# A change to a kernel

A Trainium2 kernel in Tile. Each change is traced through the code before it is run; then its result is given, and at the end why.

## The inputs

From the reference program:

~~~python
D_MODEL = 1024
BATCH = 1
SEQ = 256
DEPTH = 2
HGRN_HEADS = 8
HGRN_EXPAND = 128
HGRN_VDIM = 128
HGRN_KEY_WIDTH = HGRN_HEADS * HGRN_EXPAND
HGRN_VAL_WIDTH = HGRN_HEADS * HGRN_VDIM
HGRN_SCALE = HGRN_EXPAND ** -0.5
CHUNK = 64
F_MIN = 1e-6
CONV_CH = D_MODEL
CONV_K = 3
D_FF = 2816
N_EXPERTS = 8
TOP_K = 2
EPS = 1e-6
N_DENSE = (DEPTH + 1) // 2
N_MOE = DEPTH // 2
IN_SPLITS = (HGRN_KEY_WIDTH, HGRN_KEY_WIDTH, HGRN_VAL_WIDTH, HGRN_VAL_WIDTH,
             CONV_CH, CONV_CH, CONV_CH, D_MODEL, D_MODEL)
IN_WIDTH = sum(IN_SPLITS)
kernel_name = "hgrn2_shortconv_gated_merge_moe"
_drawn_inputs = setup_inputs
def setup_inputs(seed: int = 0) -> dict:
    key = jax.random.key(seed)
    ks = jax.random.split(key, 20)
    nrm = lambda k, shape, fan_in: jax.random.normal(k, shape, jnp.float32) * (fan_in ** -0.5)
    gain = lambda k, shape: 1.0 + 0.05 * jax.random.normal(k, shape, jnp.float32)
    return {
        "x": jax.random.normal(ks[0], (BATCH, SEQ, D_MODEL), jnp.float32),
        "w_in": nrm(ks[1], (DEPTH, D_MODEL, IN_WIDTH), D_MODEL),
        "lower_bounds": 0.1 * jax.random.normal(ks[2], (DEPTH, HGRN_KEY_WIDTH), jnp.float32),
        "hgrn_norm_w": gain(ks[3], (DEPTH, HGRN_VDIM)),
        "conv_w": nrm(ks[4], (DEPTH, CONV_K, CONV_CH), CONV_K),
        "w_proj_hgrn": nrm(ks[5], (DEPTH, HGRN_VAL_WIDTH, D_MODEL), HGRN_VAL_WIDTH),
        "w_proj_conv": nrm(ks[6], (DEPTH, CONV_CH, D_MODEL), CONV_CH),
        "w_out": nrm(ks[7], (DEPTH, D_MODEL, D_MODEL), D_MODEL),
        "norm_mix": gain(ks[8], (DEPTH, D_MODEL)),
        "norm_ffn": gain(ks[9], (DEPTH, D_MODEL)),
        "dense_w1": nrm(ks[10], (N_DENSE, D_MODEL, D_FF), D_MODEL),
        "dense_w3": nrm(ks[11], (N_DENSE, D_MODEL, D_FF), D_MODEL),
        "dense_w2": nrm(ks[12], (N_DENSE, D_FF, D_MODEL), D_FF),
        "router_w": nrm(ks[13], (N_MOE, D_MODEL, N_EXPERTS), D_MODEL),
        "expert_w1": nrm(ks[14], (N_MOE, N_EXPERTS, D_MODEL, D_FF), D_MODEL),
        "expert_w3": nrm(ks[15], (N_MOE, N_EXPERTS, D_MODEL, D_FF), D_MODEL),
        "expert_w2": nrm(ks[16], (N_MOE, N_EXPERTS, D_FF, D_MODEL), D_FF),
        "final_norm": gain(ks[17], (D_MODEL,)),
    }
def setup_inputs(seed=0):
    import zlib
    import numpy as np
    out = dict(_drawn_inputs(seed))
    spreads = {}
    factors = {'lower_bounds': 4.987}
    for name, (base, spread) in spreads.items():
        noise = np.random.default_rng([zlib.crc32(name.encode()), seed]).standard_normal(out[name].shape)
        drawn = base * np.exp(spread * noise) if base else spread * noise
        out[name] = __import__('jax').numpy.asarray(drawn.astype(out[name].dtype))
    for name, factor in factors.items():
        out[name] = (out[name] * factor).astype(out[name].dtype)
    return out
~~~

## The kernel

This version passes the check below. Parts that the changes do not touch are left out, as marked.

~~~python
from collections import deque
from contextlib import ExitStack, nullcontext
import concourse.bass as bass
import concourse.tile as tile
from concourse import mybir
from concourse._compat import with_exitstack
from concourse.masks import make_identity
F32 = mybir.dt.float32
F32R = mybir.dt.float32r
I32 = mybir.dt.int32
AF = mybir.ActivationFunctionType
ALU = mybir.AluOpType
AX = mybir.AxisListType
D = 1024
KT = D // 128
S = 256
TT = S // 128
H = 8
NL = 2
FF = 2816
NE = 8
EPS = 1e-6
# ... lines 23 to 28 stand in the diff
                 dense_w2, router_w, expert_w1, expert_w3, expert_w2, final_norm, out):
    nc = tc.nc
    PS = bass.MemoryType.PSUM
    consts = ctx.enter_context(tc.tile_pool(name="consts", bufs=1))
    raws = ctx.enter_context(tc.tile_pool(name="raws", bufs=4))
    his = ctx.enter_context(tc.tile_pool(name="his", bufs=3))
    los = ctx.enter_context(tc.tile_pool(name="los", bufs=2))
    big = ctx.enter_context(tc.tile_pool(name="big", bufs=1))
    small = ctx.enter_context(tc.tile_pool(name="small", bufs=2))
    psum = ctx.enter_context(tc.tile_pool(name="psum", bufs=2, space=PS))
    def bc_row(ap1d, n):
        return bass.AP(tensor=ap1d.tensor, offset=ap1d.offset, ap=[[0, 128], [1, n]])
    def split(src, hi, lo):
        nc.scalar.activation(hi, src, AF.Copy)
        nc.vector.tensor_tensor(lo, src, hi.bitcast(F32), op=ALU.subtract)
    ring = {"raw": deque([None] * 4), "lo": deque([None]), "fine": 0, "order": []}
    def more(*tags):
        ring["raw"].extend(tags)
    def less(*tags):
        for tag in tags:
            if tag in ring["raw"]:
                ring["raw"].remove(tag)
    def from_ring(kind, pool, shape, dt):
        tag = ring[kind][0]
        ring[kind].rotate(-1)
        if tag is None:
            return pool.tile(shape, dt, tag=kind, name="w" + kind)
        return big.tile(shape, dt, tag=tag, name="w" + kind)
    def wload(src2d, k0, nk, c0, ncol):
        ap = src2d[k0 * 128:(k0 + nk) * 128, c0:c0 + ncol].rearrange("(k p) c -> p k c", p=128)
        r = from_ring("raw", raws, [128, nk, ncol], F32)
        nc.sync.dma_start(r, ap)
        hi = his.tile([128, nk, ncol], F32R, tag="hi", name="whi")
        lo = from_ring("lo", los, [128, nk, ncol], F32R)
        order = ring["order"].pop(0) if ring["order"] else (None, None)
        step = 512 if ring["fine"] else nk * ncol
        ring["fine"] = max(ring["fine"] - 1, 0)
        rf, hf, lf = (a.rearrange("p k c -> p (k c)") for a in (r, hi, lo))
        for k in range(0, nk * ncol, step):
            ks = slice(k, k + step)
            with behind(order[0]):
                nc.scalar.activation(hf[:, ks], rf[:, ks], AF.Copy)
# ... lines 71 to 76 stand in the diff
        return [(None, None), (None, None), (None, d), (a, d)]
    beside = []
    def tick():
        while beside:
            try:
                next(beside[0])
                return
            except StopIteration:
                beside.pop(0)
    def flush(left=0):
        while len(beside) > left:
            tick()
    def mm_cols(src2d, c0, ncol, hh, hl, after={}):
        nct = ncol // 128
        ps = psum.tile([128, nct, S], F32, tag="mm", name="psb")
        nh = (KT * ncol + 2047) // 2048
        per = KT // nh
        for half in range(nh):
            wh, wl = wload(src2d, half * per, per, c0, ncol)
            for k in range(per):
                kt = half * per + k
                for ct in range(nct):
                    cs = slice(ct * 128, ct * 128 + 128)
                    first = kt == 0 and ct % 2 == 0
                    last = kt == KT - 1
                    o = ps[:, ct, :]
                    nc.tensor.matmul(o, wh[:, k, cs], hh[:, kt, :], start=first, stop=False,
                                     skip_group_check=True)
                    nc.tensor.matmul(o, wh[:, k, cs], hl[:, kt, :], start=False, stop=False,
                                     skip_group_check=True)
                    nc.tensor.matmul(o, wl[:, k, cs], hh[:, kt, :], start=False, stop=last,
                                     skip_group_check=True)
                for step in after.get(kt, ()):
                    step()
            tick()
        return ps
    def mm_toks(src2d, c0, hh, hl, after={}):
        ps = psum.tile([128, TT, 512], F32, tag="mm", name="psa")
        for half in range(2):
            wh, wl = wload(src2d, half * 4, 4, c0, 512)
            for k in range(4):
                kt = half * 4 + k
                for t in range(TT):
                    ts = slice(t * 128, t * 128 + 128)
                    o = ps[:, t, :]
                    nc.tensor.matmul(o, hh[:, kt, ts], wh[:, k, :], start=kt == 0, stop=False)
                    nc.tensor.matmul(o, hh[:, kt, ts], wl[:, k, :], start=False, stop=False)
                    nc.tensor.matmul(o, hl[:, kt, ts], wh[:, k, :], start=False, stop=kt == KT - 1)
                for step in after.get(kt, ()):
                    step()
            tick()
        return ps
    xt = consts.tile([128, TT, D], F32, name="xt")
    xsrc = x[0].rearrange("(t p) d -> p t d", p=128)
    prow = [consts.tile([n, 128], F32, name="prow") for n in (16, 80)]
    MIX, FFN_, CONV, LB, PEND = 0, 16, 32, 80, 96
    nc.scalar.dma_start(prow[0], norm_mix.rearrange("l (c p) -> (l c) p", p=128))
    nc.sync.dma_start(xt[:, 0, :], xsrc[:, 0, :])
    nc.sync.dma_start(xt[:, 1, :], xsrc[:, 1, :])
# ... lines 136 to 138 left out
    ident = consts.tile([128, 128], F32, name="ident")
    make_identity(nc, ident)
    mhalf = consts.tile([128, 2 * H], F32, name="mhalf")
    nc.vector.memset(mhalf, -0.5)
    msq = consts.tile([128, 2, TT], F32, name="msq")
    rstd = consts.tile([128, TT], F32, name="rstd")
    def square(t, dh, tag="st11"):
        cs = slice(dh * 512, dh * 512 + 512)
        nc.scalar.activation(big.tile([128, 512], F32, tag=tag, name="junk"), xt[:, t, cs], AF.Square, scale=1.0 / 32,
                             accum_out=msq[:, dh, t:t + 1])
    def make_rstd(ts=slice(0, TT)):
        r = rstd[:, ts]
        nc.vector.scalar_tensor_tensor(r, msq[:, 0, ts], EPS, msq[:, 1, ts], op0=ALU.add, op1=ALU.add)
        nc.gpsimd.tensor_tensor(r, r, mhalf[:, ts], op=ALU.pow)
    def big8(tag, shape, dt=F32):
        return big.tile(shape, dt, tag=tag, name=tag)
    pcol = consts.tile([128, PEND], F32, name="pcol")
    def params(i, c0, n):
        pcp = psum.tile([128, 512], F32, tag="mm", name="pcp")
        nc.tensor.transpose(pcp[:, 0:n], prow[i], ident[0:n, 0:n])
        nc.vector.tensor_copy(pcol[:, c0:c0 + n], pcp[:, 0:n])
    params(0, MIX, 16)
    def to_cols(src, tags):
        hh, hl = (big8(tag, [128, KT, S], F32R) for tag in tags)
        for j in range(KT // 2):
            ps = transposed(src, j)
            split(ps, hh[:, 2 * j:2 * j + 2, :], hl[:, 2 * j:2 * j + 2, :])
        return hh, hl
    def transposed(src, j):
        ps = psum.tile([128, 2, S], F32, tag="so"[j % 2], name="pst")
        for i in range(2):
            kt = 2 * j + i
            for t in range(TT):
                nc.tensor.transpose(ps[:, i, t * 128:t * 128 + 128], src[:, t, kt * 128:kt * 128 + 128], ident)
        return ps
    def scaled_split(src, wcol, hi, lo):
        nc.scalar.activation(hi, src, AF.Copy, scale=wcol)
        return nc.vector.scalar_tensor_tensor(lo, src, wcol, hi.bitcast(F32), op0=ALU.mult, op1=ALU.subtract)
    cur = {}
    def cols(w, half):
        if half == 0:
            cur["x"] = [big8(tag, [128, KT, S], F32R) for tag in ("hlA", "hlB")]
        hh, hl = cur["x"]
        for j in range(half * 2, half * 2 + 2):
            ps = transposed(xt, j)
            for i in range(2):
                kt = 2 * j + i
                scaled_split(ps[:, i, :], pcol[:, w + kt:w + kt + 1], hh[:, kt, :], hl[:, kt, :])
    rbc = consts.tile([128, S], F32, name="rbc")
    def make_rbc():
        make_rstd()
        dg = big.tile([128, S], F32, tag="st00", name="dg")
        for t in range(TT):
            nc.vector.tensor_scalar(dg[:, t * 128:t * 128 + 128], ident, rstd[:, t:t + 1], None, op0=ALU.mult)
        ps = psum.tile([128, S], F32, tag="o", name="prb")
        nc.tensor.matmul(ps, ones, dg, start=True, stop=True)
        nc.vector.tensor_copy(rbc, ps)
    def by_rbc(out, src):
        n = src.shape[1]
        return nc.vector.tensor_tensor(out, src, rbc[:, None, :].to_broadcast([128, n, S]), op=ALU.mult)
    ones = consts.tile([128, 128], F32, name="ones")
    nc.gpsimd.memset(ones, 1.0)
    cols(MIX, 0)
    cols(MIX, 1)
    lb = consts.tile([128, NL, H], F32, name="lb")
    om = consts.tile([128, NL, H], F32, name="om")
    def bounds():
        l0, l1 = pcol[:, LB:LB + 8], pcol[:, LB + 8:PEND]
        sm = consts.tile([128, 6, H], F32, name="sm")
        mx, e0, e1, sinv, s0, s1 = (sm[:, i, :] for i in range(6))
# ... lines 209 to 214 left out
        nc.vector.tensor_tensor(s0, e0, sinv, op=ALU.mult)
# ... lines 216 to 226 left out
    nc.gpsimd.affine_select(out=up, in_=up, pattern=[[1, 128]], compare_op=ALU.is_ge, fill=0.0,
                            base=-1, channel_multiplier=-1)
    iota = consts.tile([128, 128], F32, name="iota")
    nc.gpsimd.iota(iota, pattern=[[1, 128]], base=0, channel_multiplier=0,
                   allow_small_or_imprecise_dtypes=True)
# ... lines 232 to 249 left out
    def scores(fc, kk, qq, st):
        mul = lambda o, a, b: nc.vector.tensor_tensor(o, a, b, op=ALU.mult)
        rc = big8("bu", [128, 2, 1024])
        for g in range(2):
# ... lines 254 to 267 left out
            for t in range(TT):
                ts = slice(t * 128, t * 128 + 128)
                ps = psum.tile([128, 4, 128], F32, tag="s", name="psd")
                for i in range(4):
                    nc.tensor.matmul(ps[:, i, :], kk[g][:, i, ts], qq[g][:, i, ts], start=i == 0, stop=True,
                                     skip_group_check=True)
# ... lines 274 to 281 left out
            for m in levels:
                nb = 64 // m
                for t in range(TT):
# ... lines 285 to 287 left out
                    if m >= 32:
                        for b in range(nb):
                            rows = slice(2 * m * b, 2 * m * b + m)
                            for i in range(4):
                                nc.tensor.matmul(ps[rows, i, b, :], kk[g][:, i, t * 128 + 2 * m * b:t * 128 + 2 * m * b + m],
                                                 qv[:, i, b, m:2 * m], start=i == 0, stop=True,
                                                 skip_group_check=True)
                            nc.scalar.activation(sv[rows, :, b, m:2 * m], ps[rows, :, b, :], AF.Copy)
                        continue
                    for i in range(4):
                        nc.tensor.matmul(ps[:, i], kk[g][:, i, t * 128:t * 128 + 128],
                                         qv[:, i, :, m:2 * m], start=i == 0, stop=True,
                                         skip_group_check=True)
# ... lines 301 to 345 left out
    moe_ps, last = {}, {}
# ... lines 347 to 361 left out
        hc = big.tile([128, 4, 128], F32, tag=("st02", "st12")[t], name="hc")
        moe_ps["hc", t, half] = hc
        ps = psum.tile([128, 4, 128], F32, tag="s", name="pst")
# ... lines 365 to 369 left out
        for kt in range(half * 4, half * 4 + 4):
# ... lines 371 to 373 left out
        xw, hh, hl = (moe_ps[n] for n in ("xw", "hh", "hl"))
        cs = slice(half * 512, half * 512 + 512)
# ... lines 376 to 378 left out
        xw, hh, hl = (moe_ps[n] for n in ("xw", "hh", "hl"))
        cs = slice(half * 512, half * 512 + 512)
# ... lines 381 to 394 left out
        sel, posm, pp = (moe_ps[n][:, t] for n in ("sel", "posm", "pp"))
# ... lines 396 to 398 left out
        nc.vector.scalar_tensor_tensor(posm, pp, 1.0, sel, op0=ALU.add, op1=ALU.mult)
    def mixer(l):
        wi = w_in[l]
        hh, hl = cur["x"]
        ring["fine"] = 4
        def first():
# ... lines 405 to 414 left out
        fc, kk, qq = ([a[:, g] for g in range(2)] for a in (fall, kall, qall))
# ... lines 416 to 432 left out
        st = [[big.tile([128, 4, 128], F32, tag=f"st{g}{p}", name="st") for p in range(3)]
# ... lines 434 to 462 left out
        bu = big8("bu", [128, KT, S])
# ... lines 464 to 491 left out
        for g in range(2):
            ps = mm_cols(w_proj_conv[l], g * 512, 512, ych, ycl)
            gs = slice(g * 4, g * 4 + 4)
            nc.vector.tensor_tensor(sg[8][:, gs, :], sg[8][:, gs, :], ps, op=ALU.mult)
            if g == 0:
                flush()
                oh, ol = to_cols(on, ("hlA", "hlB"))
                if l % 2 == 1:
                    more("v", "tokA")
                    ring["lo"] = deque([None, None, "tokB"])
        mh, ml = (big8(tag, [128, KT, S], F32R) for tag in ("hlC", "hlD"))
        for g in range(2):
            ps = mm_cols(w_proj_hgrn[l], g * 512, 512, oh, ol)
            for i in range(2):
                gs = slice(g * 4 + i * 2, g * 4 + i * 2 + 2)
                nc.vector.tensor_tensor(sg[7][:, gs, :], sg[7][:, gs, :], ps[:, i * 2:i * 2 + 2, :], op=ALU.mult)
                nc.vector.tensor_tensor(sg[7][:, gs, :], sg[7][:, gs, :], sg[8][:, gs, :], op=ALU.add)
                split(sg[7][:, gs, :], mh[:, gs, :], ml[:, gs, :])
        if l % 2 == 1:
            more("sg8")
            route_start(l)
        for g in range(2):
            def done(t, src):
                cs = slice(g * 512, g * 512 + 512)
                nc.vector.tensor_tensor(xt[:, t, cs], xt[:, t, cs], src, op=ALU.add)
                if l % 2 == 1 and t == g == 1:
                    last["cols"] = route_cols(1, 1)
                    with behind(last["cols"]):
                        route_rows(1, 1)
                with behind(last.get("cols")):
                    square(t, g)
# ... lines 523 to 527 left out
            if l % 2 == 0:
                ps = mm_toks(w_out[l], 512, mh, ml, {3: [lambda: cols(FFN_ + 8 * l, 0)]})
# ... lines 530 to 532 left out
            psg = [psum.tile([128, 512], F32, tag="mm", name="psa") for _ in range(TT)]
            parts = [wload(w_out[l], 0, 4, 512, 512)]
            parts.append(wload(w_out[l], 4, 4, 512, 512))
            for t in range(TT):
                for kt in range(KT):
                    wh, wl = (a[:, kt % 4, :] for a in parts[kt // 4])
                    ts = slice(t * 128, t * 128 + 128)
                    o = psg[t]
                    nc.tensor.matmul(o, mh[:, kt, ts], wh, start=kt == 0, stop=False)
                    nc.tensor.matmul(o, mh[:, kt, ts], wl, start=False, stop=False)
                    nc.tensor.matmul(o, ml[:, kt, ts], wh, start=False, stop=kt == KT - 1)
                    for step, *args in PLAN.get(t * KT + kt, ()):
# ... lines 545 to 555 left out
    def dense(l):
        hh, hl = cur["x"]
        ring["fine"] = 4
        enter = {1: [lambda: cols(FFN_ + 8 * l, 1)], 5: [make_rbc]}
        j = l // 2
        pend = None
        ys = []
        def load(c0, n, d0, dn):
            return wload(dense_w2[j], c0 // 128, n // 128, d0, dn)
        def down(c0, n, ah, al, w, dh, cs):
            nt = n // 128
            for k in range(nt):
                for t in range(TT):
                    ts = slice(t * 128, t * 128 + 128)
                    o, wh, wl = ys[t * 2 + dh], w[0][:, k, cs], w[1][:, k, cs]
                    last = c0 + n == FF and k == nt - 1
                    nc.tensor.matmul(o, ah[:, k, ts], wh, start=c0 == 0 and k == 0, stop=False)
                    nc.tensor.matmul(o, ah[:, k, ts], wl, start=False, stop=False)
                    nc.tensor.matmul(o, al[:, k, ts], wh, start=False, stop=last)
        lo_, hi_ = slice(0, 512), slice(512, 1024)
        for ci, (c0, n) in enumerate(FCH):
            nt = n // 128
            pa = mm_cols(dense_w1[j], c0, n, hh, hl, enter if ci == 0 else {})
            sa = big8(("fc", "kk")[ci % 2], [128, nt, S])
            by_rbc(sa, pa)
            nc.scalar.activation(sa, sa, AF.Silu)
            pb = mm_cols(dense_w3[j], c0, n, hh, hl)
            nc.vector.tensor_tensor(sa, sa, pb, op=ALU.mult)
            ah = big8(("qq", "v")[ci % 2], [128, nt, S], F32R)
            al = big8(("bu", "sg7")[ci % 2], [128, nt, S], F32R)
            split(sa, ah, al)
            if ci == 0:
                ys = [psum.tile([128, 512], F32, tag="o" if i < 2 else "s", name="y") for i in range(4)]
            elif c0 + n < FF:
                for dh in range(2):
                    down(*pend, load(*pend[:2], dh * 512, 512), dh, lo_)
            else:
                def add(dh):
                    cs = (lo_, hi_)[dh]
                    for t in range(TT):
                        nc.vector.scalar_tensor_tensor(xt[:, t, cs], ys[t * 2 + dh], rstd[:, t:t + 1], xt[:, t, cs],
                                                       op0=ALU.mult, op1=ALU.add)
                    for t in range(TT):
                        square(t, dh)
                w0 = load(*pend[:2], 0, 512)
                w = load(c0, n, 0, 1024)
                down(*pend, w0, 0, lo_)
                down(c0, n, ah, al, w, 0, lo_)
                add(0)
                ring["lo"] = deque(["tokB"])
                w1 = load(*pend[:2], 512, 512)
                ring["lo"] = deque([None])
                down(*pend, w1, 1, lo_)
                cols(MIX + 8 * (l + 1), 0)
                down(c0, n, ah, al, w, 1, hi_)
                add(1)
            pend = (c0, n, ah, al)
    def finish():
        fin = big8("bu", [128, TT, D])
        osrc = out[0].rearrange("(t p) d -> p t d", p=128)
        for t in range(TT):
            make_rstd(slice(t, t + 1))
        for t in range(TT):
            for dh in range(2):
                cs = slice(dh * 512, dh * 512 + 512)
                nc.vector.scalar_tensor_tensor(fin[:, t, cs], xt[:, t, cs], rstd[:, t:t + 1], wbf[:, cs],
                                               op0=ALU.mult, op1=ALU.mult)
# ... lines 623 to 644 stand in the diff
                nc.vector.tensor_tensor(tmp, lg, s, op=ALU.mult)
                nc.vector.tensor_reduce(top[:, i, :], tmp, axis=AX.X, op=ALU.add)
            nc.vector.tensor_tensor(mx2, top[:, 0, :], top[:, 1, :], op=ALU.max)
            for i in range(2):
                nc.vector.tensor_tensor(top[:, i, :], top[:, i, :], mx2, op=ALU.subtract)
            nc.scalar.activation(top, top, AF.Exp)
            nc.vector.tensor_tensor(mx2, top[:, 0, :], top[:, 1, :], op=ALU.add)
            nc.vector.reciprocal(mx2, mx2)
            for i in range(2):
                nc.vector.tensor_tensor(top[:, i, :], top[:, i, :], mx2, op=ALU.mult)
            for t in range(TT):
                nc.vector.tensor_scalar(gates[:, t, :], s1[:, t, :], top[:, 0, t:t + 1], None, op0=ALU.mult)
                nc.vector.scalar_tensor_tensor(gates[:, t, :], s2[:, t, :], top[:, 1, t:t + 1], gates[:, t, :],
                                               op0=ALU.mult, op1=ALU.add)
        def late():
            nc.vector.tensor_scalar(s1, rank, 0.0, None, op0=ALU.is_equal)
            nc.vector.tensor_scalar(s2, rank, 1.0, None, op0=ALU.is_equal)
            make_gates()
            for t in range(TT):
# ... lines 664 to 857 stand in the diff
            dense(l)
        else:
            moe(l)
_INS = ['x', 'w_in', 'lower_bounds', 'hgrn_norm_w', 'conv_w', 'w_proj_hgrn', 'w_proj_conv', 'w_out',
        'norm_mix', 'norm_ffn', 'dense_w1', 'dense_w3', 'dense_w2', 'router_w', 'expert_w1',
        'expert_w3', 'expert_w2', 'final_norm']
_OUTS = [((1, 256, 1024), 'float32')]
def kernel(**inputs):
    import numpy as _np
    import concourse.bacc as _bacc
    import concourse.tile as _tile
    from concourse import mybir as _mybir
    from concourse.bass_utils import run_bass_kernel_spmd as _run
    nc = _bacc.Bacc("TRN2", target_bir_lowering=False, num_devices=1)
    arrays, args = {}, []
    for name in _INS:
        a = _np.ascontiguousarray(inputs[name])
        arrays[f"in_{name}_dram"] = a
        args.append(nc.dram_tensor(f"in_{name}_dram", a.shape, _mybir.dt.from_np(a.dtype), kind="ExternalInput").ap())
    for i, (shape, dtype) in enumerate(_OUTS):
        dt = _mybir.dt.from_np(_np.dtype(dtype))
        args.append(nc.dram_tensor(f"out_{i}_dram", shape, dt, kind="ExternalOutput").ap())
    with _tile.TileContext(nc) as tc:
        trunk_kernel(tc, *args)
    r = _run(nc, [arrays], core_ids=[0])
    got = tuple(r.results[0][f"out_{i}_dram"] for i in range(len(_OUTS)))
    return got[0]
~~~

## The check

Each version is built for the chip and then run in the instruction-level simulator with its race detector on. The run must end, and the outputs must be finite and agree with the reference within bounds. A version can fail by a data race, a semaphore race, a deadlock, NaN or inf, wrong values, a read of memory that it has not written, or a refusal by the build. The simulator fills memory that was never written with NaN and refuses most reads of bytes that still belong to an earlier tile. Tile gives a tile its slot at its first write; tiles of one tag take their slots in the order in which the code first writes them, while other ready work may be reordered; a deadlock over slots is found when the kernel is built.

## Change 1, to the kernel above

~~~diff
--- before.py
+++ after.py
@@ -23,6 +23,8 @@
 F_MIN = 1e-6
 QSCALE = 128 ** -0.5
 FCH = [(c, min(512, FF - c)) for c in range(0, FF, 512)]
+ECH = [(0, 1024), (1024, 1024), (2048, 768)]
+CAP = 96
 @with_exitstack
 def trunk_kernel(ctx: ExitStack, tc: tile.TileContext, x, w_in, lower_bounds, hgrn_norm_w, conv_w,
                  w_proj_hgrn, w_proj_conv, w_out, norm_mix, norm_ffn, dense_w1, dense_w3,
@@ -71,6 +73,10 @@
             with behind(order[1]):
                 nc.vector.tensor_tensor(lf[:, ks], rf[:, ks], hf[:, ks].bitcast(F32), op=ALU.subtract)
         return hi, lo
+    def wraw(src2d, k0, nk, c0, ncol):
+        r = from_ring("raw", raws, [128, nk, ncol], F32)
+        nc.sync.dma_start(r, src2d[k0 * 128:(k0 + nk) * 128, c0:c0 + ncol].rearrange("(k p) c -> p k c", p=128))
+        return r
     def behind(ins):
         return nullcontext() if ins is None else tc.issue_after(ins.ins)
     def ORDER(a, d):
@@ -623,22 +629,21 @@
                 nc.sync.dma_start(osrc[:, t, cs], fin[:, t, cs])
     def moe(l):
         j = l // 2
-        ring["fine"] = 4
         make_rstd()
-        less("bu", "kk")
-        more("hlC", "hlD")
+        rstdb = big.tile([128, TT, 128], F32, tag="st10", name="rstdb")
+        for t in range(TT):
+            nc.scalar.activation(rstdb[:, t, :], ones, AF.Copy, scale=rstd[:, t:t + 1])
+        less("kk")
+        more("kk", "tokB")
         hh, hl, lg, rank, sel, posm, pp = (moe_ps[n] for n in ("hh", "hl", "lg", "rank", "sel", "posm", "pp"))
         s1 = consts.tile([128, TT, NE], F32, name="sel1")
         s2 = consts.tile([128, TT, NE], F32, name="sel2")
-        rg = consts.tile([128, TT, NE, 2], F32, name="rg")
-        sc = consts.tile([128, NE, 2], F32, name="sc")
-        nc.vector.tensor_copy(rg[:, :, :, 0], rstd[:, :, None].to_broadcast([128, TT, NE]))
+        gates = consts.tile([128, TT, NE], F32, name="gates")
         cnt = consts.tile([128, 1], F32, name="cnt")
         cnti = consts.tile([128, 1], I32, name="cnti")
         tmp = consts.tile([128, TT, NE], F32, name="rtmp")
         top = consts.tile([128, 2, TT], F32, name="top")
         mx2 = consts.tile([128, TT], F32, name="mx2")
-        gates = rg[:, :, :, 1]
         def make_gates():
             nc.vector.tensor_tensor(lg, lg, rstd[:, :, None].to_broadcast([128, TT, NE]), op=ALU.mult)
             for i, s in enumerate((s1, s2)):
@@ -664,194 +669,193 @@
                 nc.tensor.matmul(pp[:, 2, :], ones, sel[:, t, :], start=False, stop=t == 1, skip_group_check=True)
             nc.vector.tensor_reduce(cnt, pp[:, 2, :], axis=AX.X, op=ALU.max)
             nc.vector.tensor_copy(cnti, cnt)
+        PW = CAP + NE * CAP + 64
+        P2 = big8("sg7", [128, TT, PW], F32R)
+        P = [P2[:, t] for t in range(TT)]
+        nc.gpsimd.memset(P2[:, :, 0:CAP].bitcast(F32), 0.0)
+        nc.gpsimd.memset(P2[:, :, CAP + NE * CAP:PW].bitcast(F32), 0.0)
+        PT2 = big8("hlC", [128, 2, 4, S], F32R)
+        nc.gpsimd.memset(PT2.bitcast(F32), 0.0)
         def slots(base):
-            P2 = big8("sg7", [128, TT, NE, 128], F32R)
-            P = [P2[:, t] for t in range(TT)]
             def hot(e2, ts=range(TT)):
                 for t in ts:
                     for e in (2 * e2, 2 * e2 + 1):
-                        d = nc.vector.tensor_scalar(P[t][:, e, :], iota, float(base + 1), posm[:, t, e:e + 1],
-                                                    op0=ALU.add, op1=ALU.is_equal)
+                        d = nc.vector.tensor_scalar(P[t][:, CAP + CAP * e:2 * CAP + CAP * e], iota[:, 0:CAP], float(base + 1),
+                                                    posm[:, t, e:e + 1], op0=ALU.add, op1=ALU.is_equal)
                 return d
-            def hot_t():
-                PT = big8("v", [128, NE, S], F32R)
-                for e2 in range(NE // 2):
-                    ps = psum.tile([128, 2, S], F32, tag="s", name="ppt")
-                    for i in range(2):
-                        for t in range(TT):
-                            nc.tensor.transpose(ps[:, i, t * 128:t * 128 + 128],
-                                                P[t][:, 2 * e2 + i, :].bitcast(F32), ident)
-                    nc.scalar.activation(PT[:, 2 * e2:2 * e2 + 2, :], ps, AF.Copy)
-                if base == 0:
-                    by_slot(0, slice(1, 2))
-                return PT
+            def turn_hot(e):
+                PT = PT2[:, e % 2]
+                for t in range(TT):
+                    ps = psum.tile([128, 4, 128], F32, tag="s", name="ppt")
+                    for w, c0 in enumerate([CAP + CAP * e] + [CAP * e + 32 * g for g in range(3)]):
+                        nc.tensor.transpose(ps[:, w, :], P[t][:, c0:c0 + 128].bitcast(F32), ident)
+                    ts = slice(t * 128, t * 128 + 128)
+                    nc.scalar.activation(PT[0:CAP, 0, ts], ps[0:CAP, 0, :], AF.Copy)
+                    nc.vector.tensor_copy(PT[CAP:128, 1:4, ts], ps[CAP:128, 1:4, :])
             def gather(e2, first=False):
-                xh = big8(("bu", "fc")[e2 % 2], [128, KT, 256], F32R)
-                xl = big8(("kk", "qq")[e2 % 2], [128, KT, 256], F32R)
-                def prod(pg, jj, part, t):
+                xf = big8(("bu", "hlD")[e2 % 2], [128, KT, 2 * CAP])
+                pc = slice(CAP + 2 * CAP * e2, CAP + 2 * CAP * e2 + 256)
+                def prod(pg, jj, t):
                     for i in range(2):
                         dsl = slice((2 * jj + i) * 128, (2 * jj + i) * 128 + 128)
-                        last["prod"] = nc.tensor.matmul(pg[:, i, :], part[:, t, dsl], P[t][:, 2 * e2:2 * e2 + 2, :],
-                                                        start=t == 0 and i == 0, stop=t == 1,
-                                                        skip_group_check=True)
-                def take(pg, jj, part):
-                    js = slice(2 * jj, 2 * jj + 2)
-                    if part is hh:
-                        nc.scalar.activation(xh[:, js, :], pg, AF.Copy)
-                    elif jj == 1:
-                        nc.scalar.activation(xl[:, js, :], pg, AF.Copy)
-                    else:
-                        last["gather"] = nc.vector.tensor_copy(xl[:, js, :], pg)
+                        for part in (hh, hl):
+                            last["prod"] = nc.tensor.matmul(pg[:, i, :], part[:, t, dsl], P[t][:, pc],
+                                                            start=t == 0 and i == 0 and part is hh,
+                                                            stop=t == 1 and part is hl, skip_group_check=True)
+                def factors():
+                    pr = psum.tile([128, 2 * CAP], F32, tag="s", name="pr")
+                    rb = big.tile([128, 2 * CAP], F32, tag="st00", name="rb")
+                    for t in range(TT):
+                        nc.tensor.matmul(pr, rstdb[:, t, :], P[t][:, pc.start:pc.start + 2 * CAP].bitcast(F32),
+                                         start=t == 0, stop=t == 1)
+                    nc.scalar.activation(rb, pr, AF.Copy)
+                    return rb
+                def take(pg, jj, rb):
+                    last["gather"] = nc.vector.tensor_tensor(xf[:, 2 * jj:2 * jj + 2, :], pg[:, :, 0:2 * CAP],
+                                                             rb[:, None, :].to_broadcast([128, 2, 2 * CAP]), op=ALU.mult)
                 if first:
                     hot(e2, [0])
-                    pgs = {}
+                    pgs = []
                     for jj in range(KT // 2):
-                        if jj < 2:
+                        if jj % 2 == 0:
                             both = psum.tile([128, 2, 2, 256], F32, tag="mm", name="pg")
-                        for pi, part in enumerate((hh, hl)):
-                            if jj < 2:
-                                pgs[jj, pi] = both[:, pi]
-                            elif jj == 2:
-                                pgs[jj, pi] = psum.tile([128, 2, 256], F32, tag="s", name="pg")
-                            if jj < 3:
-                                prod(pgs[jj, pi], jj, part, 0)
+                        pgs.append(both[:, jj % 2])
+                        prod(pgs[jj], jj, 0)
                     route_slots(1)
                     last["hot"] = hot(e2, [1])
+                    rb = factors()
                     for jj in range(KT // 2):
-                        for pi, part in enumerate((hh, hl)):
-                            if jj == 3:
-                                pgs[jj, pi] = psum.tile([128, 2, 256], F32, tag="os"[pi], name="pg")
-                                prod(pgs[jj, pi], jj, part, 0)
-                            prod(pgs[jj, pi], jj, part, 1)
-                            take(pgs[jj, pi], jj, part)
+                        prod(pgs[jj], jj, 1)
+                        take(pgs[jj], jj, rb)
                 else:
+                    rb = factors()
                     for jj in range(KT // 2):
-                        for part in (hh, hl):
-                            pg = psum.tile([128, 2, 256], F32, tag="s", name="pg")
-                            for t in range(TT):
-                                prod(pg, jj, part, t)
-                            take(pg, jj, part)
-                by_slot(e2, slice(0, 1 if first else 2))
-                return xh, xl
-            def by_slot(e2, which):
-                pr = psum.tile([128, 2, 2], F32, tag="s", name="pr")
-                for i in range(2):
+                        pg = psum.tile([128, 2, 256], F32, tag="s", name="pg")
+                        for t in range(TT):
+                            prod(pg, jj, t)
+                        take(pg, jj, rb)
+                return xf
+            def lanes(out, by_lane, w, n, start, stop, rounds=range(3)):
+                for g in rounds:
+                    for lane in range(4):
+                        c0 = n * (g if lane < 3 else 3)
+                        nc.tensor.matmul(out(g)[32 * lane:32 * lane + 32, 0:n], by_lane(g if lane == 3 else lane, lane),
+                                         w[:, c0:c0 + n], start=start and g != 1, stop=stop, skip_group_check=True)
+            def up_proj(src, c0, n, ps, xf, e):
+                for part in range(KT // 2):
+                    w = wraw(src, part * 2, 2, c0, n)
+                    for k in range(2):
+                        kt = part * 2 + k
+                        s0 = (e % 2) * CAP
+                        lanes(lambda g: ps[:, g, :], lambda g, lane: xf[:, kt, s0 + 32 * g:s0 + 32 * g + 32], w[:, k], n // 4,
+                              kt == 0, kt == KT - 1)
+                    tick()
+            def turn(e, c0, n, sa, ys):
+                th = his.tile([128, 6, 128], F32, tag="hi", name="the")
+                sf = sa.rearrange("p g c -> p (g c)")
+                pa = psum.tile([128, 4, 128], F32, tag="s", name="pta")
+                for k in range(4):
+                    nc.tensor.transpose(pa[:, k, :], sf[:, k * 128:k * 128 + 128], ident)
+                nc.scalar.activation(th[:, 0:4, :], pa, AF.Copy)
+                pb = psum.tile([128, 2, 128], F32, tag="s", name="ptb")
+                if n == 1024:
+                    for k in range(2):
+                        nc.tensor.transpose(pb[:, k, :], sf[:, (4 + k) * 128:(4 + k) * 128 + 128], ident)
+                    nc.vector.tensor_copy(th[:, 4:6, :], pb)
+                else:
+                    one = lambda o, a, b, first: nc.tensor.matmul(o, a, b, start=first, stop=True, skip_group_check=True)
+                    for g in range(3):
+                        one(pb[:, 1, 32 * g:32 * g + 32], sa[:, g, 64:192], ident[:, CAP:128], g == 0)
+                    one(pb[0:64, 0, 0:CAP], sf[:, 512:576], ident[:, 0:CAP], False)
+                    for g in range(3):
+                        one(pb[64:128, 0, 32 * g:32 * g + 32], sa[:, g, 0:64], ident[:, CAP:128], False)
+                    nc.vector.tensor_copy(th[:, 4:6, 0:CAP], pb[:, :, 0:CAP])
+                return e, c0, n, th, ys
+            def down(e, c0, n, th, ys, final=False):
+                out = lambda g: ys[g // 2][:, 256 * (g % 2):256 * (g % 2) + 256]
+                def stat(k):
+                    if k < 6:
+                        return lambda g, lane: th[:, k, 32 * g:32 * g + 32]
+                    return lambda g, lane: th[:, 2 * g + k - 6, CAP:128]
+                ws = []
+                for k in range(n // 128):
+                    if k % 2 == 0:
+                        w = wraw(expert_w2[j, e], c0 // 128 + k, 2, 0, D)
+                        ws += [w[:, 0], w[:, 1]]
+                    if not final:
+                        lanes(out, stat(k), ws[k], 256, c0 == k == 0, c0 + 128 * k + 128 == FF)
+                if final:
+                    for rounds in (range(2), range(2, 3)):
+                        for k in range(n // 128):
+                            lanes(out, stat(k), ws[k], 256, False, c0 + 128 * k + 128 == FF, rounds)
+                if c0 + n == FF:
+                    y = los.tile([128, 2, 3 * 256], F32R, tag="lo", name="y")
+                    for cs, src in ((slice(0, 512), ys[0]), (slice(512, 768), ys[1][:, 0:256])):
+                        split(src, y[:, 0, cs], y[:, 1, cs])
+                    beside.append(scatter(e, y))
+            def scatter(e, y):
+                PT = PT2[:, e % 2]
+                for dh in range(2):
+                    cs = slice(dh * 512, dh * 512 + 512)
                     for t in range(TT):
-                        nc.tensor.matmul(pr[:, i, which], P[t][:, 2 * e2 + i, :].bitcast(F32),
-                                         rg[:, t, 2 * e2 + i, which], start=t == 0 and i == 0, stop=t == 1,
-                                         skip_group_check=True)
-                nc.vector.tensor_copy(sc[:, 2 * e2:2 * e2 + 2, which], pr[:, :, which])
-            def up_proj(src, c0, n, o, xh, xl, es):
-                nh = (KT * n + 2047) // 2048
-                per = KT // nh
-                for half in range(nh):
-                    wh, wl = wload(src, half * per, per, c0, n)
-                    for k in range(per):
-                        kt = half * per + k
-                        nc.tensor.matmul(o, xh[:, kt, es], wh[:, k, :], start=kt == 0, stop=False)
-                        nc.tensor.matmul(o, xh[:, kt, es], wl[:, k, :], start=False, stop=False)
-                        nc.tensor.matmul(o, xl[:, kt, es], wh[:, k, :], start=False, stop=kt == KT - 1)
-            def turn(e, c0, n, ci, sa, ys):
-                nt = n // 128
-                ps = psum.tile([128, nt, 128], F32, tag="s", name="pta")
-                for k in range(nt):
-                    nc.tensor.transpose(ps[:, k, :], sa[:, k * 128:k * 128 + 128], ident)
-                ah = big.tile([128, nt, 128], F32R, tag=f"st{ci % 2}1", name="ahe")
-                al = big.tile([128, nt, 128], F32R, tag=f"st{ci % 2}2", name="ale")
-                split(ps, ah, al)
-                return e, c0, n, ah, al, ys
-            def down(e, c0, n, ah, al, ys, PT, halves=(0, 1)):
-                nt = n // 128
-                for d0, dn in ([(h * 512, 512) for h in halves] if n == 512 else [(0, 1024)]):
-                    wh, wl = wload(expert_w2[j, e], c0 // 128, nt, d0, dn)
-                    for dh in range(dn // 512):
-                        for k in range(nt):
-                            o = ys[d0 // 512 + dh]
-                            ds_ = slice(dh * 512, dh * 512 + 512)
-                            first = c0 == 0 and k == 0
-                            end = c0 + n == FF and k == nt - 1
-                            nc.tensor.matmul(o, ah[:, k, :], wh[:, k, ds_], start=first, stop=False)
-                            nc.tensor.matmul(o, ah[:, k, :], wl[:, k, ds_], start=False, stop=False)
-                            nc.tensor.matmul(o, al[:, k, :], wh[:, k, ds_], start=False, stop=end)
-                if c0 + n == FF:
-                    if e % 2 == 0:
-                        last["y"] = big8("tokA", [128, 2, D], F32R)
-                        for dh in range(2):
-                            cs = slice(dh * 512, dh * 512 + 512)
-                            gated(ys[dh], e, [last["y"][:, q, cs] for q in range(2)])
-                        return
-                    for dh in range(2):
-                        cs = slice(dh * 512, dh * 512 + 512)
-                        odd = [big.tile([128, 512], F32R, tag=tag, name="y")
-                               for tag in (("st01", "st02"), ("st00", "st10"))[dh]]
-                        gated(ys[dh], e, odd)
-                        for t in range(TT):
-                            ps = psum.tile([128, 512], F32, tag="mm" if e == NE - 1 and dh == 1 else "s", name="psc")
-                            for i, y in enumerate(([last["y"][:, q, cs] for q in range(2)], odd)):
-                                for q in range(2):
-                                    nc.tensor.matmul(ps, PT[:, e - 1 + i, t * 128:t * 128 + 128], y[q],
-                                                     start=i == q == 0, stop=i == q == 1)
-                            nc.vector.tensor_tensor(xt[:, t, cs], xt[:, t, cs], ps, op=ALU.add)
-                            if e == NE - 1:
-                                square(t, dh, "kk")
-            def gated(src, e, y):
-                g = sc[:, e, 1:2]
-                nc.scalar.activation(y[0], src, AF.Copy, scale=g)
-                nc.vector.scalar_tensor_tensor(y[1], src, g, y[0].bitcast(F32), op0=ALU.mult, op1=ALU.subtract)
+                        ts = slice(t * 128, t * 128 + 128)
+                        ps = psum.tile([128, 512], F32, tag="mm" if e == NE - 1 and dh == 1 else "s", name="psc")
+                        work = [(slice(0, 512), 0, slice(0, 512))]
+                        if dh == 1:
+                            work = [(slice(0, 256), 0, slice(512, 768))]
+                            work += [(slice(256, 512), 1 + g, slice(g * 256, g * 256 + 256)) for g in range(3)]
+                        for i, (o, w, c) in enumerate(work):
+                            for q in range(2):
+                                nc.tensor.matmul(ps[:, o], PT[:, w, ts], y[:, q, c], start=i == q == 0,
+                                                 stop=q == 1 and i in (0, 3), skip_group_check=True)
+                        nc.vector.scalar_tensor_tensor(xt[:, t, cs], ps, gates[:, t, e:e + 1], xt[:, t, cs],
+                                                       op0=ALU.mult, op1=ALU.add)
+                        if e == NE - 1:
+                            square(t, dh, "kk")
+                        yield
             pend = None
-            PT = None
             if base > 0:
                 hot(0)
             nxt = gather(0, base == 0)
-            if base == 0:
-                c, d = last["cols"], last["hot"]
-                ring["order"] = [(None, None), (None, d), (c, d), (c, d)]
             d_gather, p_gather = last["gather"], last["prod"]
             for e in range(NE):
                 if e % 2 == 0:
-                    xh, xl = nxt
-                es = slice((e % 2) * 128, (e % 2) * 128 + 128)
+                    xf = nxt
                 ys = [psum.tile([128, 512], F32, tag="o", name="ye") for _ in range(2)]
-                for ci, (c0, n) in enumerate(FCH):
+                for ci, (c0, n) in enumerate(ECH):
                     final = e == NE - 1 and c0 + n == FF
-                    if final:
-                        ring["fine"] = 5
-                    ab = psum.tile([128, 2, 512], F32, tag="mm", name="ab")
-                    up_proj(expert_w1[j, e], c0, n, ab[:, 0, 0:n], xh, xl, es)
+                    pa = psum.tile([128, 4, 256], F32, tag="mm", name="pa")
+                    up_proj(expert_w1[j, e], c0, n, pa, xf, e)
                     if e == 0 and ci == 0:
                         with behind(d_gather), behind(p_gather):
                             for e2 in range(1, NE // 2):
                                 hot(e2)
                             if base == 0:
                                 late()
-                    if base == 0 and e == 0 and ci == 4:
-                        less("tokA")
-                    if e == 0 and ci == 3:
-                        less("v")
-                        PT = hot_t()
                     if pend is not None:
                         pend = turn(*pend)
-                    up_proj(expert_w3[j, e], c0, n, ab[:, 1, 0:n], xh, xl, es)
-                    if e % 2 == 1 and e + 1 < NE and ci == 2:
-                        less("fc", "qq")
-                        nxt = gather(e // 2 + 1)
-                    if pend is not None and not final:
-                        down(*pend, PT)
-                    sa = big.tile([128, n], F32, tag=f"st{ci % 2}0", name="sae")
-                    nc.scalar.activation(sa, ab[:, 0, 0:n], AF.Silu, scale=sc[:, e, 0:1])
-                    nc.vector.scalar_tensor_tensor(sa, ab[:, 1, 0:n], sc[:, e, 0:1], sa, op0=ALU.mult, op1=ALU.mult)
-                    if final:
-                        down(*pend, PT, [0])
-                        end = turn(e, c0, n, ci, sa, ys)
-                        down(*pend, PT, [1])
-                        down(*end, PT)
-                    pend = (e, c0, n, ci, sa, ys)
+                    pb = psum.tile([128, 4, 256], F32, tag="mm", name="pb")
+                    up_proj(expert_w3[j, e], c0, n, pb, xf, e)
+                    if ci == 1:
+                        turn_hot(e)
+                        if e % 2 == 1 and e + 1 < NE:
+                            nxt = gather(e // 2 + 1)
+                    q = n // 4
+                    sa = his.tile([128, 3, q], F32, tag="hi", name="sae")
+                    nc.scalar.activation(sa, pa[:, 0:3, 0:q], AF.Silu)
+                    nc.vector.tensor_tensor(sa, sa, pb[:, 0:3, 0:q], op=ALU.mult)
+                    if pend is not None:
+                        down(*pend)
+                    pend = (e, c0, n, sa, ys)
+            down(*turn(*pend), final=True)
+            flush()
         slots(0)
         finish()
         n_max = nc.values_load(cnti[0:1, 0:1], min_val=0, max_val=S)
-        with tc.If(n_max > 128):
-            slots(128)
-            finish()
+        for base in (CAP, 2 * CAP):
+            with tc.If(n_max > base):
+                slots(base)
+                finish()
     for l in range(NL):
         mixer(l)
         if l % 2 == 0:
~~~

### Trace

1. Hunks in order.
- Constants `ECH` (chunks 1024, 1024, 768) and `CAP = 96`.
- `wraw`: DMA into the raw ring, no hi/lo split.
- Head of `moe`: new `rstdb` (tag st10), ring edits `less("kk")`, `more("kk", "tokB")`, `gates` becomes its own tile.
- `P2` (sg7, F32R, width 928) and `PT2` (hlC, F32R) are made outside `slots` and memset on GpSimd.
- `hot`, `turn_hot`, `gather`: `xf` fp32 in bu/hlD, `pr` in PSUM tag s, `rb` in st00.
- `lanes`, `up_proj`, `turn`, `down`, `scatter`: column-tiled fp32 matmuls; tags mm, s, o, hi, lo.
- Main loop over `ECH`; two `tc.If` blocks with base 96 and 192.

2. Raw ring against tag bu. The diff replaces `less("bu", "kk")` by `less("kk")`. Is bu still in the ring? The old removal suggests that a `more("bu", ...)` runs before `moe`; that line would lie in the left-out lines 523 to 555, so it is not confirmed. Supposing bu is in the ring: `xf = big8(("bu", "hlD")[e2 % 2], ...)` holds the only slot of bu (`big` has bufs=1) through experts 0 and 1. A `wraw` tile for expert 0 would draw tag bu within one turn of the ring, wait for the release of `xf`, whose readers include the matmuls that need that weight. That is a slot cycle. The printed `more` calls are "v", "tokA", "sg8", "kk", "tokB" only, so the question stays open.

3. Other ring tags. The removed `less("tokA")`, `less("v")`, `less("fc", "qq")` protected `last["y"]`, `PT` and `xh/xl`, which no longer use those tags. `ring["lo"] = deque([None, None, "tokB"])` is consulted only by `wload`, which `moe` no longer calls. Where `moe_ps["hh"]`, `moe_ps["hl"]` live is left out; if either sits in tokB, the new `more("kk", "tokB")` collides with `gather(3)` at e = 5. The mixer gives tokB to the lo ring at l = 1 right after `to_cols(on, ...)`, which points to tokB being free there. `square(t, dh, "kk")` writes a junk tile with no reader, so sharing kk with raw tiles only delays it.

4. Sizes. `wraw(src, part * 2, 2, c0, n)`: 2 × 1024 × 4 = 8 KiB, equal to the old 4 × 512 × 4. `P2`: 2 × 928 × 4 = 7424 B against 8192 before. `PT2`: 2 × 4 × 256 × 4 = 8192 B. `xf` 6144 B, `y` 6144 B, `th` and `sa` 3072 B. PSUM: `pa`, `pb` are 4 KiB, as `psb`; s tiles at most 2 KiB. No tag grows.

5. `P2` coverage. PW = 96 + 768 + 64 = 928. Memsets cover 0:96 and 864:928; `hot` covers 96 + 96e : 192 + 96e. `gather(0)` reads `pc` = 96:352, but `hot(0)` writes only 96:288. Columns 288:352 belong to expert 2, written by `hot(e2)` under `if e == 0 and ci == 0`, after `gather(0, base == 0)`. The two memsets skip them.
- `P2` takes the slot of sg7. That tag held earlier tiles: `sg[7]` is read in the mixer by `split(sg[7][:, gs, :], ...)`, and `dense` puts `al` in "sg7".
- So the first `prod(pgs[jj], jj, 0)` reads `P[0][:, 96:352]`, of which bytes 288 × 4 to 352 × 4 per partition have no write under the name `P2`.
- Does a later write order before it? `hot(1..3)` is traced after, and sits `with behind(d_gather), behind(p_gather)`; Tile makes it a write after the read.
- The extra columns only reach `pg[:, :, 192:256]`, which `take` drops (`pg[:, :, 0:2 * CAP]`), so values would be unharmed. The read itself still covers bytes of an earlier tile, which the simulator refuses. In the old code `P[t][:, 2 * e2:2 * e2 + 2, :]` matched `hot` exactly.
- For e2 = 3, `pc` = 672:928 is covered by `hot(3)` and the tail memset. Only the first gather of base 0 is exposed.

6. `turn_hot(e)` runs at ci = 1, after all `hot`. Reads: e = 0: 96:224, 0:128, 32:160, 64:192; e = 7: 768:896, 672:800 to 736:864, all written. Window g row 96 maps to column 96e + 32g + 96, slot 32g of expert e, as `scatter` needs. One hazard: ScalarE reads `ps[0:CAP, 0, :]` and VectorE reads `ps[CAP:128, 1:4, :]` in one bank; these are quadrants 0 to 2 against quadrant 3, which the Trainium skill's PSUM page treats as free of collision. Rows of `PT` not copied are zero from the memset.

7. F32R legality. `nc.gpsimd.memset(P2[...].bitcast(F32), 0.0)` writes F32R tiles through an fp32 view, later consumed as F32R matmul operands. Whether the build accepts that producer, the Trainium skill does not say. Likewise for fp32 matmuls with 32-column outputs at partitions 0, 32, 64, 96; the output start partition names the column tile and 96 is among the allowed starts. A refusal here is possible, not shown.

8. Start flags in `lanes`. `pa` rows g are 1 KiB: g = 0, 1 share bank 0, g = 2 is in bank 1. `start and g != 1`: each lane clears its own quadrant at g = 0 and g = 2; g = 1 finds clear bits and overwrites. In `down`, `out(0)`, `out(1)` share `ys[0]`, `out(2)` is `ys[1]`; same pattern holds. Lanes 0 to 2 hold slot group lane × column quarter g; lane 3 holds group g × quarter 3. `Silu` reads `pa[:, 0:3, 0:q]`, all written.

9. `turn`, n = 768, q = 192. `sf` is 576 wide; four transposes cover 0:512. th[4] needs ff 512:576 (`sf[:, 512:576]`, partitions 0:64) and 576:640 (`sa[:, g, 0:64]` lane 3, partitions 64:128); th[5] is `sa[:, g, 64:192]`. The first `one` with start clears all four quadrants of the bank, the others overwrite parts that are disjoint in columns or in quadrants. `stat(k)` for k < 6 reads columns 0:96 only, and 768 // 128 = 6. For n = 1024, k = 6, 7 read `th[:, 2g + k - 6, 96:128]`, ff 768 + 128(k − 6), correct.

10. Slots. hi has 3 bufs: `sa` prev, `th`, `sa` new; the next `th` reuses the slot of an `sa` already consumed by `turn`. `ys` of e + 1 is first written in `down` after the `split` of `ys` of e. The final `down` holds 3 raw tiles in a ring of at least 4. A paused `scatter` holds no s tile, since it yields after the add. Its four steps run on the 4 ticks of the next `up_proj`, before `turn_hot(e + 2)`. The mm tag for e = 7 is free once `sa` is formed. These close; whether tag o is still held by `pp` depends on left-out lines, and `late()` reads it at ci = 0 before the first write of `ys`.

11. Weighing. Possible build faults: the bu cycle of step 2 and operand legality of step 7; both rest on unseen lines or unknown builder rules. The fault shown by printed lines is step 5: on every schedule the first `prod` reads `P[0][:, 288:352]` before any write to it, in a slot that held `sg[7]`. The forecast is a refused read of bytes belonging to an earlier tile, with a deadlock or refusal at build as the alternatives.

Verdict before the run: it reads memory that it has not written, or goes out of bounds (chance of passing: 7 in 100).

### Result

The version read memory that it had not written, or went out of bounds.

~~~text
RuntimeError: Attempt to read data for sbuf tensor sg7_7748 (id: 535) accessed memory that's potentially conflicting with
  - sg7_5630 (line 160, id: 396)
~~~

## Trying a fix

Step 5 found it: sg7_7748 is `P2`, and sg7_5630 is an earlier sg7 tile made by `big8` at line 160. Columns 288:352 need a write before the first `prod`; zeroing all of `P2` supplies it for both t and keeps the 256-column operand.

~~~diff
--- before.py
+++ after.py
@@ -673,6 +673,5 @@
         P2 = big8("sg7", [128, TT, PW], F32R)
         P = [P2[:, t] for t in range(TT)]
-        nc.gpsimd.memset(P2[:, :, 0:CAP].bitcast(F32), 0.0)
-        nc.gpsimd.memset(P2[:, :, CAP + NE * CAP:PW].bitcast(F32), 0.0)
+        nc.gpsimd.memset(P2.bitcast(F32), 0.0)
         PT2 = big8("hlC", [128, 2, 4, S], F32R)
         nc.gpsimd.memset(PT2.bitcast(F32), 0.0)
~~~

The one memset precedes every `hot` and every `prod`, so columns 288:352 hold zeros at the first gather, and `take` drops their products. Later `hot` calls overwrite the zeros in tracked order. The tile, its 7424 bytes and its tag stay the same, so no slot cycle is added. The remaining risk is a fault hidden behind this early stop, in the column-tiled matmuls, `turn`, the scatter or the left-out lines. Chance of passing: 80 in 100.

The patched version passed the check.

The run confirms that the patched version builds and agrees with the reference; it was not run on a chip. The patch only quiets the check: `take` drops the products of the added zeros, so no kept value changes. It also orders more than needed, since `hot` now follows a memset of its own columns, which the two memsets avoided; that possible overlap is given up. Zeroing columns 288:352 alone is the narrower place.

## Why change 1 failed

The rule is the check's own: most reads of bytes that still belong to an earlier tile are refused, this matmul's among them, whether or not the result is kept. Before the change, the span read for each expert pair was the span that `hot` had written for it. By the code, a chip would keep the same values with the gap unwritten, because each moving column feeds its own output column alone.

The trace in hindsight. Step 5 decided it, and step 11 put its weight there. Step 1 is loose in one label: `scatter` multiplies F32R tiles (`PT`, `y`) into all 128 partitions, so its matmuls are neither fp32 nor column-tiled. The transposes of `turn`, and its `one` calls into `pb[:, 1, ...]`, also write all 128 partitions, so they are fp32 but not column-tiled. Nothing in the forecast rests on the label.

Step 2 (bu in the raw ring), step 3 (tokB) and the tag o doubt of step 10 rested on left-out lines; step 7 rested on builder rules. The result settles them for the check: the failing version already built, so there was no slot cycle and no refusal, and the patched version, which keeps those lines apart from the merged `P2` memset, passed. How a chip treats the F32R tiles memset through an fp32 view is not run.

To carry over. When a change leaves a matmul operand wider than the columns its producer has written so far (256 read, 2 × 96 written), list the writes to that tile before its first read, padding included. In a reused tag the simulator refuses the unwritten columns even when their results are dropped.
